# Ordering of the deferred h2 residual split against the router chain and the first expert's gather

A Trainium2 kernel in Tile, reviewed for correctness before it was run.

## The reference

~~~python
import math
import jax
import jax.numpy as jnp
from jax import lax
import numpy as np
D_MODEL = 2048
BATCH = 1
SEQ = 256
DEPTH = 1
CHUNK = 64
Q_BLOCK = 128
EPS = 1e-6
SB_HEADS = 4
HEAD_DIM = 128
SB_WIDTH = SB_HEADS * HEAD_DIM
FOX_HEADS = 4
FOX_WIDTH = FOX_HEADS * HEAD_DIM
SSM_HEAD_DIM = 64
SSM_HEADS = 16
SSM_INNER = SSM_HEADS * SSM_HEAD_DIM
SSM_GROUPS = 2
SSM_STATE = 128
CONV_WIDTH = 4
SSM_CONV_DIM = SSM_INNER + 2 * SSM_GROUPS * SSM_STATE
N_BRANCH = 3
IN_PROJ_SIZES = (SB_WIDTH, SB_WIDTH, SB_WIDTH,
                 FOX_WIDTH, FOX_WIDTH, FOX_WIDTH, FOX_HEADS,
                 SSM_INNER, SSM_CONV_DIM, SSM_HEADS,
                 N_BRANCH * D_MODEL)
IN_PROJ_WIDTH = sum(IN_PROJ_SIZES)
N_EXPERTS = 16
N_EXPERT_GROUPS = 4
EXPERTS_PER_GROUP = N_EXPERTS // N_EXPERT_GROUPS
TOPK_GROUPS = 1
TOP_K = 2
D_FF_EXPERT = 1024
kernel_name = 'hybrid_sb_fox_ssd_moe_encoder'
def rms_norm(x, gain):
    xf = x.astype(jnp.float32)
    y = xf * lax.rsqrt(jnp.mean(xf * xf, axis=-1, keepdims=True) + EPS)
    return (y * gain.astype(jnp.float32)).astype(x.dtype)
def split_heads(u, n_heads):
    b, s, _ = u.shape
    return u.reshape(b, s, n_heads, -1)
def query_blocks(u):
    b, s = u.shape[:2]
    u = u.reshape((b, s // Q_BLOCK, Q_BLOCK) + u.shape[2:])
    return jnp.moveaxis(u, 1, 0)
def merge_query_blocks(u):
    u = jnp.moveaxis(u, 0, 1)
    return u.reshape((u.shape[0], -1) + u.shape[3:])
def stick_breaking_attention(q, k, v):
    s_len, d = q.shape[1], q.shape[-1]
    scale = d ** -0.5
    k_pos = jnp.arange(s_len)
    def block(args):
        q_blk, blk = args
        q_pos = blk * Q_BLOCK + jnp.arange(Q_BLOCK)
        z = jnp.einsum('bqhd,bkhd->bhqk', q_blk, k).astype(jnp.float32) * scale
        past = k_pos[None, :] < q_pos[:, None]
        log_keep = jnp.where(past, jax.nn.log_sigmoid(-z), 0.0)
        suffix = lax.cumsum(log_keep, axis=3, reverse=True)
        between = jnp.concatenate([suffix[..., 1:], jnp.zeros_like(suffix[..., :1])], axis=-1)
        weight = jnp.where(past, jnp.exp(jax.nn.log_sigmoid(z) + between), 0.0)
        return jnp.einsum('bhqk,bkhd->bqhd', weight.astype(v.dtype), v)
    n_blk = s_len // Q_BLOCK
    out = lax.map(block, (query_blocks(q), jnp.arange(n_blk)))
    return merge_query_blocks(out)
def forgetting_attention(q, k, v, log_f):
    s_len, d = q.shape[1], q.shape[-1]
    scale = d ** -0.5
    k_pos = jnp.arange(s_len)
    f_cum = lax.cumsum(log_f.astype(jnp.float32), axis=1)
    f_key = jnp.swapaxes(f_cum, 1, 2)[:, :, None, :]
    def block(args):
        q_blk, fq_blk, blk = args
        q_pos = blk * Q_BLOCK + jnp.arange(Q_BLOCK)
        logits = (jnp.einsum('bqhd,bkhd->bhqk', q_blk, k).astype(jnp.float32) * scale
                  + jnp.swapaxes(fq_blk, 1, 2)[..., None] - f_key)
        mask = k_pos[None, :] <= q_pos[:, None]
        p = jax.nn.softmax(jnp.where(mask, logits, -jnp.inf), axis=-1)
        return jnp.einsum('bhqk,bkhd->bqhd', p.astype(v.dtype), v)
    n_blk = s_len // Q_BLOCK
    out = lax.map(block, (query_blocks(q), query_blocks(f_cum), jnp.arange(n_blk)))
    return merge_query_blocks(out)
def causal_depthwise_conv(u, w, bias):
    width, ch = w.shape
    out = lax.conv_general_dilated(u, w[:, None, :], window_strides=(1,),
                                   padding=[(width - 1, 0)],
                                   dimension_numbers=('NWC', 'WIO', 'NWC'),
                                   feature_group_count=ch)
    return out + bias
def ssd_chunked(x, dt, a, b_mat, c_mat):
    bsz, s_len, n_h, p = x.shape
    g, n = b_mat.shape[-2:]
    hg = n_h // g
    nc = s_len // CHUNK
    xc = (x * dt[..., None]).reshape(bsz, nc, CHUNK, g, hg, p)
    log_a = (dt * a).reshape(bsz, nc, CHUNK, g, hg)
    bc = b_mat.reshape(bsz, nc, CHUNK, g, n)
    cc = c_mat.reshape(bsz, nc, CHUNK, g, n)
    a_cum = lax.cumsum(log_a, axis=2)
    idx = jnp.arange(CHUNK)
    causal = (idx[:, None] >= idx[None, :])[:, :, None, None]
    seg = a_cum[:, :, :, None] - a_cum[:, :, None, :]
    decay = jnp.exp(jnp.where(causal, seg, -jnp.inf))
    cb = jnp.einsum('bclgn,bcsgn->bclsg', cc, bc)
    y_diag = jnp.einsum('bclsg,bclsgh,bcsghp->bclghp', cb, decay, xc)
    to_end = jnp.exp(a_cum[:, :, -1:] - a_cum)
    states = jnp.einsum('bclgn,bclgh,bclghp->bcghpn', bc, to_end, xc)
    chunk_decay = jnp.exp(a_cum[:, :, -1])
    def step(h, inp):
        st, dec = inp
        return h * dec[..., None, None] + st, h
    h0 = jnp.zeros_like(states[:, 0])
    _, h_in = lax.scan(step, h0, (jnp.moveaxis(states, 1, 0), jnp.moveaxis(chunk_decay, 1, 0)))
    h_in = jnp.moveaxis(h_in, 0, 1)
    y_off = jnp.einsum('bclgn,bcghpn,bclgh->bclghp', cc, h_in, jnp.exp(a_cum))
    return (y_diag + y_off).reshape(bsz, s_len, n_h, p)
def mamba2_mixer(z, xbc, dt_raw, conv_w, conv_b, dt_bias, a_log, d_skip, g_norm):
    b, s, _ = z.shape
    xbc = jax.nn.silu(causal_depthwise_conv(xbc, conv_w, conv_b))
    xs, b_mat, c_mat = jnp.split(xbc, [SSM_INNER, SSM_INNER + SSM_GROUPS * SSM_STATE], axis=-1)
    x_h = xs.reshape(b, s, SSM_HEADS, SSM_HEAD_DIM)
    dt = jax.nn.softplus((dt_raw + dt_bias).astype(jnp.float32))
    a = -jnp.exp(a_log.astype(jnp.float32))
    y = ssd_chunked(x_h, dt, a,
                    b_mat.reshape(b, s, SSM_GROUPS, SSM_STATE),
                    c_mat.reshape(b, s, SSM_GROUPS, SSM_STATE))
    y = y + d_skip.astype(jnp.float32)[:, None] * x_h
    y = y.reshape(b, s, SSM_INNER).astype(z.dtype)
    return rms_norm(y * jax.nn.silu(z), g_norm)
def grouped_moe(h, w_router, b_router, w_gate, w_up, w_down):
    b, s, d = h.shape
    t = h.reshape(b * s, d)
    n_tok = t.shape[0]
    affinity = jax.nn.sigmoid((t @ w_router).astype(jnp.float32))
    sel = (affinity + b_router.astype(jnp.float32)).reshape(n_tok, N_EXPERT_GROUPS, EXPERTS_PER_GROUP)
    group_score = lax.top_k(sel, 2)[0].sum(-1)
    _, g_idx = lax.top_k(group_score, TOPK_GROUPS)
    group_mask = jax.nn.one_hot(g_idx, N_EXPERT_GROUPS, dtype=jnp.float32).sum(1) > 0
    masked = jnp.where(group_mask[:, :, None], sel, -jnp.inf).reshape(n_tok, N_EXPERTS)
    _, e_idx = lax.top_k(masked, TOP_K)
    w_sel = jnp.take_along_axis(affinity, e_idx, axis=-1)
    w_sel = w_sel / jnp.sum(w_sel, axis=-1, keepdims=True)
    combine = jnp.sum(jax.nn.one_hot(e_idx, N_EXPERTS, dtype=jnp.float32) * w_sel[..., None], axis=1)
    combine = combine.astype(t.dtype)
    y = jnp.zeros_like(t)
    for e in range(N_EXPERTS):
        act = jax.nn.silu(t @ w_gate[e]) * (t @ w_up[e])
        y = y + combine[:, e:e + 1] * (act @ w_down[e])
    return y.reshape(b, s, d)
def setup_inputs(seed: int = 0) -> dict:
    key = jax.random.key(seed)
    ks = iter(jax.random.split(key, 40))
    L, D, E, F = DEPTH, D_MODEL, N_EXPERTS, D_FF_EXPERT
    def nrm(shape, scale):
        return jax.random.normal(next(ks), shape, jnp.float32) * scale
    x = nrm((BATCH, SEQ, D), 1.0)
    c = nrm((BATCH, D), 1.0)
    w_ada = nrm((L, D, 6 * D), 0.5 * D ** -0.5)
    b_ada = nrm((L, 6 * D), 0.02)
    g_norm_mix = 1.0 + nrm((L, D), 0.02)
    w_in = nrm((L, D, IN_PROJ_WIDTH), D ** -0.5)
    b_fgate = 3.0 + nrm((L, FOX_HEADS), 0.5)
    g_q_fox = 1.0 + nrm((L, HEAD_DIM), 0.02)
    g_k_fox = 1.0 + nrm((L, HEAD_DIM), 0.02)
    conv_w = nrm((L, CONV_WIDTH, SSM_CONV_DIM), CONV_WIDTH ** -0.5)
    conv_b = nrm((L, SSM_CONV_DIM), 0.02)
    dt0 = jnp.exp(jax.random.uniform(next(ks), (L, SSM_HEADS), jnp.float32,
                                     math.log(1e-3), math.log(1e-1)))
    dt_bias = dt0 + jnp.log(-jnp.expm1(-dt0))
    a_log = jnp.log(jax.random.uniform(next(ks), (L, SSM_HEADS), jnp.float32, 1.0, 16.0))
    d_skip = 1.0 + nrm((L, SSM_HEADS), 0.02)
    g_ssm_norm = 1.0 + nrm((L, SSM_INNER), 0.02)
    w_branch_sb = nrm((L, SB_WIDTH, D), SB_WIDTH ** -0.5)
    w_branch_fox = nrm((L, FOX_WIDTH, D), FOX_WIDTH ** -0.5)
    w_branch_ssm = nrm((L, SSM_INNER, D), SSM_INNER ** -0.5)
    w_out = nrm((L, D, D), D ** -0.5)
    g_norm_ffn = 1.0 + nrm((L, D), 0.02)
    w_router = nrm((D, E), D ** -0.5)
    b_router = nrm((E,), 0.01)
    w_e_gate = nrm((L, E, D, F), D ** -0.5)
    w_e_up = nrm((L, E, D, F), D ** -0.5)
    w_e_down = nrm((L, E, F, D), F ** -0.5)
    return {'x': x, 'c': c, 'w_ada': w_ada, 'b_ada': b_ada, 'g_norm_mix': g_norm_mix,
            'w_in': w_in, 'b_fgate': b_fgate, 'g_q_fox': g_q_fox, 'g_k_fox': g_k_fox,
            'conv_w': conv_w, 'conv_b': conv_b, 'dt_bias': dt_bias, 'a_log': a_log,
            'd_skip': d_skip, 'g_ssm_norm': g_ssm_norm, 'w_branch_sb': w_branch_sb,
            'w_branch_fox': w_branch_fox, 'w_branch_ssm': w_branch_ssm, 'w_out': w_out,
            'g_norm_ffn': g_norm_ffn, 'w_router': w_router, 'b_router': b_router,
            'w_e_gate': w_e_gate, 'w_e_up': w_e_up, 'w_e_down': w_e_down}
def reference(x, c, w_ada, b_ada, g_norm_mix, w_in, b_fgate, g_q_fox, g_k_fox,
              conv_w, conv_b, dt_bias, a_log, d_skip, g_ssm_norm, w_branch_sb,
              w_branch_fox, w_branch_ssm, w_out, g_norm_ffn, w_router, b_router,
              w_e_gate, w_e_up, w_e_down):
    b, s, d = x.shape
    offsets = []
    acc = 0
    for size in IN_PROJ_SIZES[:-1]:
        acc += size
        offsets.append(acc)
    cond = jax.nn.silu(c)
    for layer in range(DEPTH):
        mod = (cond @ w_ada[layer] + b_ada[layer])[:, None, :]
        shift_m, scale_m, gate_m, shift_f, scale_f, gate_f = jnp.split(mod, 6, axis=-1)
        h = rms_norm(x, g_norm_mix[layer]) * (1.0 + scale_m) + shift_m
        (sb_q, sb_k, sb_v, fx_q, fx_k, fx_v, fx_f,
         ssm_z, ssm_xbc, ssm_dt, gate_logits) = jnp.split(h @ w_in[layer], offsets, axis=-1)
        o_sb = stick_breaking_attention(split_heads(sb_q, SB_HEADS), split_heads(sb_k, SB_HEADS),
                                        split_heads(sb_v, SB_HEADS)).reshape(b, s, SB_WIDTH)
        log_f = jax.nn.log_sigmoid((fx_f + b_fgate[layer]).astype(jnp.float32))
        o_fox = forgetting_attention(rms_norm(split_heads(fx_q, FOX_HEADS), g_q_fox[layer]),
                                     rms_norm(split_heads(fx_k, FOX_HEADS), g_k_fox[layer]),
                                     split_heads(fx_v, FOX_HEADS), log_f).reshape(b, s, FOX_WIDTH)
        o_ssm = mamba2_mixer(ssm_z, ssm_xbc, ssm_dt, conv_w[layer], conv_b[layer],
                             dt_bias[layer], a_log[layer], d_skip[layer], g_ssm_norm[layer])
        gates = jax.nn.sigmoid(gate_logits).reshape(b, s, N_BRANCH, d)
        merged = (gates[:, :, 0] * (o_sb @ w_branch_sb[layer])
                  + gates[:, :, 1] * (o_fox @ w_branch_fox[layer])
                  + gates[:, :, 2] * (o_ssm @ w_branch_ssm[layer]))
        x = x + gate_m * (merged @ w_out[layer])
        h = rms_norm(x, g_norm_ffn[layer]) * (1.0 + scale_f) + shift_f
        x = x + gate_f * grouped_moe(h, w_router, b_router, w_e_gate[layer],
                                     w_e_up[layer], w_e_down[layer])
    return x
_drawn_inputs = setup_inputs
def setup_inputs(seed=0):
    import zlib
    import numpy as np
    out = dict(_drawn_inputs(seed))
    spreads = {}
    factors = {'g_norm_mix': 6.998,
     'b_fgate': 3.609,
     'g_q_fox': 8.0,
     'g_k_fox': 8.0,
     'conv_b': 27.495,
     'd_skip': 200.0,
     'g_ssm_norm': 33.844,
     'g_norm_ffn': 6.646,
     'b_router': 6.77}
    for name, (base, spread) in spreads.items():
        noise = np.random.default_rng([zlib.crc32(name.encode()), seed]).standard_normal(out[name].shape)
        drawn = base * np.exp(spread * noise) if base else spread * noise
        out[name] = jnp.asarray(drawn.astype(out[name].dtype))
    for name, factor in factors.items():
        out[name] = (out[name] * factor).astype(out[name].dtype)
    return out
~~~

## The kernel before

This version deadlocked:

~~~text
DeadlockException: Deadlock detected!
Tile wr_6823 (needed by I-6824, InstDMACopy from kernel.py::742) is waiting for a slot of tag 'wr' (without tag= or offset=, a tile's tag is its name) of pool 'wraw' (bufs=6); all of that tag's slots are held by wr_6570, wr_6581, wr_6587, wr_6593, wr_6599, wr_6605.
Tile wr_6863 (needed by I-6864, InstDMACopy from kernel.py::742) is waiting for a slot of tag 'wr' (without tag= or offset=, a tile's tag is its name) of pool 'wrawb' (bufs=1); all of that tag's slots are held by wr_6621.
Tile O_6615 (needed by I-6616, InstTensorTensor from kernel.py::880) is waiting for a slot of tag 'O' (without tag= or offset=, a tile's tag is its name) of pool 'constb' (bufs=1); all of that tag's slots are held by O_6405.
Tile mx_6470 (needed by I-6471, InstMatmult from kernel.py::930) is waiting for a slot of tag 'mx' (without tag= or offset=, a tile's tag is its name) of pool 'mxp' (bufs=2); all of that tag's slots are held by mx_6438, mx_6463.
Tile Or_6935 (needed by I-6936, InstTensorScalarPtr from kernel.py::886) is waiting for a slot of tag 'Or' (without tag= or offset=, a tile's tag is its name) of pool 'constb' (bufs=1); all of that tag's slots are held by Or_6617.
Tile wr_6879 (needed by I-6880, InstDMACopy from kernel.py::742) is waiting for a slot of tag 'wr' (without tag= or offset=, a tile's tag is its name) of pool 'wrawc' (bufs=1); all of that tag's slots are held by wr_6637.
[cut]
~~~

Parts that the change does not touch are left out, as marked.

~~~python
import math
from contextlib import ExitStack, contextmanager, nullcontext
import concourse.bass as bass
import concourse.tile as tile
from concourse import mybir
from concourse.masks import make_identity
from concourse._compat import with_exitstack
F32 = mybir.dt.float32
F32R = mybir.dt.float32r
BF16 = mybir.dt.bfloat16
U32 = mybir.dt.uint32
I32 = mybir.dt.int32
AF = mybir.ActivationFunctionType
ALU = mybir.AluOpType
AX = mybir.AxisListType
PSUM = bass.MemoryType.PSUM
DRAM = bass.MemoryType.DRAM
P = 128
D = 2048
KD = D // P
S = 256
NT = S // P
EPS = 1e-6
NH = 4
SSM_H = 16
SSM_I = 1024
CONV = 1536
NE = 16
FF = 1024
CAP = 64
C_SBQ, C_SBK, C_SBV = 0, 512, 1024
C_FXQ, C_FXK, C_FXV, C_FXF = 1536, 2048, 2560, 3072
C_Z, C_XBC, C_DT, C_GATE = 3076, 4100, 5636, 5652
SCALE = 128 ** -0.5
NEG = -1.0e30
ADA1 = 1.1
ADA2 = 0.85
NAT = 3
ROT2 = 12
GR = ((0, 4), (4, 8), (8, 16))
MODN = (2, 2, 4, 4, 4)
MODR = (1.0, 1.2)
NRAWC = 1
NRAW2 = 3
NM = 4
NRAWB = 1
NRAW = 6
# ... lines 48 to 54 left out
):
# ... lines 56 to 62 left out
    def open_pool(**kw):
        st = ctx.enter_context(ExitStack())
        return st, st.enter_context(tc.tile_pool(**kw))
    const = ctx.enter_context(tc.tile_pool(name="const", bufs=1, side="left"))
    wraw = ctx.enter_context(tc.tile_pool(name="wraw", bufs=NRAW, side="left"))
    wspl = ctx.enter_context(tc.tile_pool(name="wspl", bufs=3, side="left"))
# ... lines 69 to 71 left out
    ident = const.tile([P, P], F32)
    make_identity(nc, ident)
    ones = const.tile([P, P], F32)
    dve.memset(ones, 1.0)
    def tri(name, op, on, scale=1, width=P, dt=F32, pl=None, bufs=None):
        t = (pl or ui).tile([P, width], dt, name=name, bufs=bufs)
# ... lines 78 to 84 left out
    nones = ui.tile([P, P], F32)
    dve.memset(nones, -1.0)
    ogt = ui.tile([P, 2 * P], F32)
    dve.memset(ogt[:, 0:P], 1.0)
    dve.tensor_copy(ogt[:, P:2 * P], gt)
    negm = ui.tile([P, P], F32)
# ... lines 91 to 93 left out
    R_GS, R_CB, R_CW, R_GQ, R_GK = 32, 40, 52, 100, 101
    crow = pre.tile([KD, P], F32)
    sp.dma_start(out=crow, in_=c[0].rearrange("(k p) -> k p", p=P))
    rows = pre.tile([P, 2, P], F32)
# ... lines 98 to 106 left out
    colt = ui.tile([P, 2, P], F32)
    cols = colt[:, 0, :]
    def bcast_row(name, src, n):
        t = const.tile([P, n], F32, name=name)
# ... lines 111 to 117 left out
    iota = const.tile([P, 2 * CAP], F32)
    pool.iota(iota.rearrange("p (a s) -> p a s", s=CAP), pattern=[[0, 2], [1, CAP]], base=1,
              channel_multiplier=0, allow_small_or_imprecise_dtypes=True)
    ecnt = const.tile([P, NE], F32)
    pool.iota(ecnt, pattern=[[-1, NE]], base=NE, channel_multiplier=0,
              allow_small_or_imprecise_dtypes=True)
    id2 = const.tile([P, P], F32)
    for i in range(2):
        dve.tensor_tensor(id2[:, i * CAP:(i + 1) * CAP], ident[:, 0:CAP], ident[:, CAP:P], op=ALU.add)
    modT = const.tile([P, 2, KD], F32)
    badT = colt[:, 1, 0:2 * KD].rearrange("p (v k) -> p v k", k=KD)
    g1T = colt[:, 1, 2 * KD:3 * KD]
    cs = const.tile([P, KD], F32)
    scl_m = const.tile([P, KD], F32)
    dram = ctx.enter_context(tc.tile_pool(name="dram", bufs=1, space=DRAM))
    sumd = dram.tile([4, D], F32)
    rowd = dram.tile([4, D], F32)
    lately = [None] * 3
    @contextmanager
    def behind_lately():
        with tc.issue_after(lately[0].ins), tc.issue_after(lately[1].ins), tc.issue_after(lately[2].ins):
            yield
    def split_w(raw, n=1024):
        ws = wspl.tile([P, 2, 1024], F32R, name="ws")
# ... lines 142 to 148 left out
    def rsqrt(p, name, ms, n):
        v = p.tile([P, n], F32, name=name + "_v")
        rsqrt.first = dve.tensor_scalar(v, ms, EPS, None, op0=ALU.add)
        r = p.tile([P, n], F32, name=name + "_r")
        rsqrt.root = act.activation(r, v, AF.Sqrt)
        dve.reciprocal(r, r)
        u = p.tile([P, n], F32, name=name + "_u")
# ... lines 156 to 161 left out
    RAWNAME = {wspl: "ws"}
# ... lines 163 to 170 left out
    def raw_tile(pl=None):
# ... lines 172 to 174 left out
        t = pl.tile([P, 2048], F32, name=RAWNAME.get(pl, "wr"))
# ... lines 176 to 186 left out
    def mx():
        pl = mx_pools[nmx[0] % len(mx_pools)]
        nmx[0] += 1
        t = pl.tile([P, 512], F32, name="mx")
# ... lines 191 to 199 left out
    def ada_cols(c0, cn, acc, pl, behind):
        step = 1024 // cn
        nb, b0 = cn // P, c0 // P
        for k0 in range(0, KD, step):
# ... lines 204 to 208 left out
            for j in range(step):
                k = k0 + j
                after = behind.get(k)
                with tc.issue_after(after.ins) if after else nullcontext():
                    if k == 0:
                        dve.tensor_scalar(acc, w[:, j], cs[:, k:k + 1], None, op0=ALU.mult)
# ... lines 215 to 230 left out
    def ada_rest():
        for v in (2, 4, 3, 5):
            for q in range(2):
                ac = ad.tile([P, 1024], F32, name="acc_r", bufs=2)
# ... lines 235 to 244 left out
                for i in range(2):
                    red = ad.tile([P, 512], F32, name="red")
# ... lines 247 to 250 left out
            mr = ad.tile([KD, 3, P], F32, name="red")
# ... lines 252 to 271 left out
    ada_step = Every(ada_rest())
    def mm_tok(ps, xH, xL, kx, wH, wL, first, last, ts=range(NT)):
        for t in ts:
            o = ps[t] if isinstance(ps, list) else ps[:, t, :]
            a, b = xH[:, kx, t * P:(t + 1) * P], xL[:, kx, t * P:(t + 1) * P]
            pe.matmul(o, lhsT=a, rhs=wH, start=first, stop=False)
            pe.matmul(o, lhsT=a, rhs=wL, start=False, stop=False)
            lately[2] = pe.matmul(o, lhsT=b, rhs=wH, start=False, stop=last)
    def mm_ch(ps, nb, xH, xL, kx, wH, wL, first, last):
        for b in range(nb):
            o = ps[:, b, :]
            a, l = wH[:, b * P:(b + 1) * P], wL[:, b * P:(b + 1) * P]
            pe.matmul(o, lhsT=a, rhs=xH[:, kx, :], start=first and b % 2 == 0, stop=False,
                      skip_group_check=True)
            pe.matmul(o, lhsT=a, rhs=xL[:, kx, :], start=False, stop=False, skip_group_check=True)
            pe.matmul(o, lhsT=l, rhs=xH[:, kx, :], start=False, stop=last, skip_group_check=True)
    def as_mode(ps, mode):
        return ps if mode == "tok" else ps.rearrange("p t (b s) -> p (t b) s", s=S)
# ... lines 290 to 311 left out
    def dn_tile(pl):
        t = pl.tile([P, 2, 512], F32, name="dn")
# ... lines 314 to 322 left out
    hH = h_pool.tile([P, KD, S], F32R)
    hL = h_pool.tile([P, KD, S], F32R)
# ... lines 325 to 327 left out
    U = ui.tile([P, 12, S + 4], F32)
    z = ui.tile([P, NT, SSM_I], F32)
    pool.memset(U[:, :, 0:4], 0.0)
    fqT = fi.tile([P, NH, S], F32)
    fkT = fi.tile([P, NH, S], F32)
    fv = fi.tile([P, NT, 512], F32)
    qT = si.tile([P, NH, S], F32)
    kT = si.tile([P, NH, S], F32)
    v = si.tile([P, NT, 512], F32)
# ... lines 337 to 340 left out
    yT = pre.tile([P, KD, S], F32)
# ... lines 342 to 346 left out
    def modulation():
        k0 = 0
        for n in MODN:
            acc = pre.tile([P, 2, n * P], F32, name="acc", bufs=2)
# ... lines 351 to 360 left out
    xt = [araw.tile([P, D], F32, name="wr") for _ in range(NT)]
    for t in range(NT):
        sp.dma_start(out=xt[t], in_=x_v[:, t, :])
    msx = pre.tile([P, NT], F32)
    with tc.issue_after(silu.ins):
        for t in range(NT):
            act.activation(yT[:, 8 * t:8 * t + 8, :].rearrange("p k s -> p (k s)"), xt[t],
                           AF.Square, scale=D ** -0.5, accum_out=msx[:, t:t + 1])
    rx = rsqrt(pre, "rx", msx, NT)
    rx_first = rsqrt.first
    dg = U[:, 11, 4:S + 4].rearrange("p (t s) -> p t s", s=P)
    for t in range(NT):
# ... lines 373 to 406 left out
    NG = len(GR)
# ... lines 408 to 420 left out
    def out_tiles(n, k):
        op, out_pool = open_pool(name="out" + n, bufs=1, side="right")
        outps.append(op)
        oH[n] = out_pool.tile([P, k, S], F32R, name="oH" + n)
        oL[n] = out_pool.tile([P, k, S], F32R, name="oL" + n)
    out_tiles("sb", 4)
    sbp, sb = open_pool(name="sbp", bufs=1, side="right")
    Z = sb.tile([P, NH, 384], F32)
    sp_ = sb.tile([P, NH, 384], F32)
    ls = sb.tile([P, NH, 384], F32)
# ... lines 431 to 479 left out
    smT = fx.tile([P, S], F32)
# ... lines 481 to 485 left out
    sm = ui.tile([P, NT, 20], F32)
    smx = ui.tile([P, NT, 20], F32)
    smt = ui.tile([P, NT, 20], F32)
    smu = ui.tile([P, NT, 20], F32)
# ... lines 490 to 505 left out
    lf = ui.tile([P, NT, NH], F32)
    dve.tensor_scalar(lf, sm[:, :, 0:4], -1.0, None, op0=ALU.mult)
    dt_ = sm[:, :, 4:20]
    la = ui.tile([P, NT, SSM_H], F32)
    with tc.issue_after(sm_abs.ins):
        act.activation(alog_b, alog_b, AF.Exp)
    dve.scalar_tensor_tensor(la, dt_, -1.0,
                             alog_b.rearrange("p (o n) -> p o n", o=1).to_broadcast([P, NT, SSM_H]),
                             op0=ALU.mult, op1=ALU.mult)
    sq = fx.tile([P, NH, S], F32)
    gqs = const.tile([P, 1], F32)
    dve.tensor_scalar(gqs, cols[:, R_GQ:R_GQ + 1], SCALE, None, op0=ALU.mult)
    msq = fx.tile([P, 16], F32)
# ... lines 519 to 538 left out
    pT = fx.tile([P, NH, 384], F32)
    fst = fx.tile([P, NH, NT, 3], F32)
    rg0 = fx.tile([P, NH, P], F32)
    rg1 = fx.tile([P, NH, S], F32)
# ... lines 543 to 545 left out
    for h in range(NH):
        pr = fx.tile([P, 384], F32, name="pr", bufs=2)
# ... lines 548 to 572 left out
    for b in range(12):
        o = ss.tile([P, S], F32, name="cv", bufs=2)
# ... lines 575 to 581 left out
    xs = ss.tile([P, NT, SSM_I], F32)
    xdt = ss.tile([P, NT, SSM_I], F32)
# ... lines 584 to 594 left out
    cbm = ss.tile([P, 2, 384], F32)
# ... lines 596 to 607 left out
    for h8 in range(2):
        yp = [mx() for _ in range(NT)]
        for hh in range(8):
            h = h8 * 8 + hh
            R = ss.tile([P, 384], F32, name="R", bufs=2)
# ... lines 613 to 618 left out
            M = ss.tile([P, 384], F32, name="M", bufs=3)
# ... lines 620 to 630 left out
    msy = ss.tile([P, NT], F32)
# ... lines 632 to 655 left out
    def m_tile(shape, dt):
        t = mt_pool.tile(shape, dt, name="m")
# ... lines 658 to 661 left out
    for n in range(4):
        merged = mg.tile([P, NT, 512], F32)
        for i, (name, wb, kb) in enumerate(branches):
            ps = proj(C_GATE + i * D + n * 512, "tok", lambda: ada_step(ADA2))
            sg = mg.tile([P, NT, 512], F32, name="sg")
# ... lines 667 to 699 left out
    x2 = x2_pool.tile([P, NT, D], F32)
    h2p, h2_pool = open_pool(name="h2p", bufs=1, side="right")
    h2 = [h2_pool.tile([P, NT, D], BF16, name=f"h2{i}") for i in range(3)]
    fnp, fn = open_pool(name="fnp", bufs=2, side="right")
    r2 = constb.tile([P, NT], F32, name="r2c")
    ident_b = constb.tile([P, P], BF16)
    pool.tensor_copy(ident_b, ident)
    shT = constb.tile([P, KD], F32)
# ... lines 708 to 710 left out
    shsc = fn.tile([P, 2, KD], F32, bufs=1)
    wr = fn.tile([P, KD, NE], F32, bufs=1)
    act.dma_start(out=wr, in_=w_router.rearrange("(k p) e -> p k e", p=P))
    def router_prep():
        mr = fn.tile([KD, 2, P], F32, name="prep", bufs=1)
# ... lines 716 to 728 left out
        col = fn.tile([NE, P], F32, name="prep", bufs=1)
# ... lines 730 to 733 left out
    wrA = fn.tile([P, KD, NE], F32, bufs=1)
    shr = fn.tile([P, NE], F32, bufs=1)
# ... lines 736 to 741 left out
        sp.dma_start(out=t.rearrange("p (j n) -> p j n", j=j), in_=view)
        return t
    w_out_v = w_out[0].rearrange("(k p) n -> p k n", p=P)
    mss = fn.tile([P, NT, 4], F32, bufs=1)
    le_b = tri("le_b", ALU.is_ge, 1.0, width=2 * P, dt=BF16, pl=fn, bufs=1)
    warm = fn.tile([P, 1], F32, bufs=1)
    dve.memset(warm, 1.0)
    lgp = mx()
    for n in range(4):
        c0, c1 = n * 512, (n + 1) * 512
        gch = fn.tile([P, 2, 512], F32, bufs=1)
        row_bcast(gch[:, 0, :], 0, c0, c1)
        row_bcast(gch[:, 1, :], 2, c0, c1)
        ps = dn_tile(dn_pool)
        ps = [ps[:, 0, :], mx() if n == 3 else ps[:, 1, :]]
        for k0 in range(0, KD, 4):
            raw = load_w(w_out_v, k0, 4, c0, 512)
            if k0 + 4 < KD:
                i = k0 // 8
                mm_part(ps, "tok", raw, k0 % 8, 4, mH[i], mL[i], -8 * i, KD - 1 - 8 * i)
            else:
                ws = [split_w(raw[:, i * 1024:(i + 1) * 1024]) for i in range(2)]
                for t in range(NT):
                    for k in range(k0, KD):
                        j = (k - k0) % 2 * 512
                        wH, wL = [w[:, j:j + 512] for w in ws[(k - k0) // 2]]
                        mm_tok(ps, mH[1], mL[1], k - 8, wH, wL, False, k == KD - 1, (t,))
            if k0 == 4:
                sp.dma_start(out=x2[:, :, c0:c1], in_=x_v[:, :, c0:c1])
            if n == 0 and k0 == ROT2:
                rot[0] = [wraw] * NRAW + [wrawb] * NRAWB + [wrawc] * NRAWC + [wraw2] * NRAW2
            if n == 3 and k0 == KD - 4:
                rotate([wraw] * NRAW + [wrawb] * NRAWB + [wrawc] * NRAWC + [wraw2] * NRAW2 +
                       [mt_pool] * 2 + [wspl] * 3 + [mt_pool] * 2)
        if n == 0:
            with behind_lately():
                router_prep()
        if n == 3:
            act.activation(warm, warm, AF.Sqrt)
        def h2_first(t):
            vc = fn.tile([P, 512], F32, name="vc", bufs=2)
            dve.tensor_tensor(vc, x2[:, t, c0:c1], gch[:, 1, :], op=ALU.mult)
            act.copy(h2[0][:, t, c0:c1], vc)
            return vc
        def h2_rest(t, vc):
            dve.tensor_tensor(vc, vc, h2[0][:, t, c0:c1], op=ALU.subtract)
            act.copy(h2[1][:, t, c0:c1], vc)
            dve.tensor_tensor(h2[2][:, t, c0:c1], vc, h2[1][:, t, c0:c1], op=ALU.subtract)
        if n == 3:
            late_parts = []
        for t in range(NT):
            x2T = fn.tile([P, 4, P], F32, bufs=1)
            xc = x2[:, t, c0:c1]
            tmp = fn.tile([P, 512], F32, name="tmp", bufs=2)
            dve.tensor_tensor(tmp, ps[t], gch[:, 0, :], op=ALU.mult)
            dve.tensor_tensor(xc, xc, tmp, op=ALU.add)
            pst = mx()
            for b in range(4):
                pe.transpose(pst[:, b * P:(b + 1) * P], xc[:, b * P:(b + 1) * P], ident)
            act.activation(tmp, xc, AF.Square, scale=D ** -0.5, accum_out=mss[:, t, n:n + 1])
            cp = dve.tensor_copy if n == 3 and t == 1 else act.copy
            cp(x2T, pst.rearrange("p (k s) -> p k s", s=P))
            for b in range(4):
                k = n * 4 + b
                pe.matmul(lgp[0:NE, t * P:(t + 1) * P], lhsT=wrA[:, k, :], rhs=x2T[:, b, :],
                          start=k == 0 and t == 0, stop=k == KD - 1, skip_group_check=True)
        for t in range(NT):
            vc = h2_first(t)
            if n < 3:
                h2_rest(t, vc)
            else:
                late_parts.append(vc)
    ms2 = fn.tile([P, NT], F32)
    dve.tensor_reduce(ms2, mss, axis=AX.X, op=ALU.add)
    dve.tensor_copy(r2, rsqrt(fn, "r2", ms2, NT))
    with tc.issue_after(rsqrt.root.ins):
        act.activation(warm, warm, AF.Sigmoid)
    def b3(a, n):
        return a.rearrange("p (o n) -> p o n", o=1).to_broadcast([P, NT, n])
    def small(name, *shape, dt=F32, pl=fn):
        t = pl.tile([P] + list(shape), dt, name=name, bufs=1)
        return t
    lgs = fn.tile([NE, S], F32, name="tmp", bufs=2)
    dve.tensor_copy(lgs, lgp[0:NE, 0:S])
    lgp = mx()
    lg = lgp[:, 0:NT * NE].rearrange("p (t e) -> p t e", e=NE)
    for t in range(NT):
        pe.transpose(lg[:, t, :], lgs[:, t * P:(t + 1) * P], ident[0:NE, 0:NE])
    aff = small("aff", NT, NE)
    for t in range(NT):
        dve.scalar_tensor_tensor(aff[:, t, :], lg[:, t, :], r2[:, t:t + 1], shr, op0=ALU.mult,
                                 op1=ALU.add)
    sigm = act.activation(aff, aff, AF.Sigmoid)
    sel = small("sel", NT, NE)
    dve.tensor_tensor(sel, aff, b3(brt_b, NE), op=ALU.add)
    sg4 = sel.rearrange("p t (g i) -> p (t g) i", i=4)
    prs = small("prs", NT * 4, 6)
    dve.tensor_tensor(prs[:, :, 0:3], sg4[:, :, 0:3], sg4[:, :, 1:4], op=ALU.add)
    dve.tensor_tensor(prs[:, :, 3:5], sg4[:, :, 0:2], sg4[:, :, 2:4], op=ALU.add)
    dve.tensor_tensor(prs[:, :, 5:6], sg4[:, :, 0:1], sg4[:, :, 3:4], op=ALU.add)
    gs = small("gs", NT, 4)
    dve.tensor_reduce(gs.rearrange("p t g -> p (t g)"), prs, axis=AX.X, op=ALU.max)
    def per_t(fn_):
        for t in range(NT):
            i = fn_(t)
        return i
    m4, o4 = small("m4", NT, 2), small("o4", NT, 4)
    dve.tensor_reduce(m4[:, :, 0], gs, axis=AX.X, op=ALU.max)
    per_t(lambda t: dve.scalar_tensor_tensor(o4[:, t, :], gs[:, t, :], m4[:, t, 0:1], ecnt[:, 0:4],
                                             op0=ALU.is_equal, op1=ALU.mult))
    dve.tensor_reduce(m4[:, :, 1], o4, axis=AX.X, op=ALU.max)
    per_t(lambda t: dve.tensor_scalar(o4[:, t, :], o4[:, t, :], m4[:, t, 1:2], NEG, op0=ALU.is_lt,
                                      op1=ALU.mult))
    sel4 = sel.rearrange("p t (g i) -> p (t g) i", i=4)
    dve.tensor_tensor(sel4, sel4,
                      o4.rearrange("p t (g o) -> p (t g) o", o=1).to_broadcast([P, NT * 4, 4]),
                      op=ALU.add)
    m8, sc, sd = small("m8", NT, 8), small("sc", NT, NE), small("sd", NT, NE)
    asg = small("asg", NT, NE, dt=BF16)
    per_t(lambda t: dve.max(out=m8[:, t, :], in_=sel[:, t, :]))
    per_t(lambda t: dve.tensor_scalar(sc[:, t, :], sel[:, t, :], m8[:, t, 1:2], 2.0 * NE, op0=ALU.is_gt,
                                      op1=ALU.mult))
    per_t(lambda t: dve.scalar_tensor_tensor(sd[:, t, :], sel[:, t, :], m8[:, t, 1:2], ecnt,
                                             op0=ALU.is_ge, op1=ALU.mult))
    dve.tensor_tensor(sc, sc, sd, op=ALU.add)
    per_t(lambda t: dve.max(out=m8[:, t, :], in_=sc[:, t, :]))
    chosen = per_t(lambda t: dve.tensor_scalar(asg[:, t, :], sc[:, t, :], m8[:, t, 1:2], None,
                                               op0=ALU.is_ge))
    rkp = mx()
    rk = rkp[:, 0:NT * NE].rearrange("p (t e) -> p t e", e=NE)
    le = le_b[:, 0:P]
    pe.matmul(rk[:, 0, :], lhsT=le, rhs=asg[:, 0, :], start=True, stop=True)
    pe.matmul(rk[:, 1, :], lhsT=le, rhs=asg[:, 1, :], start=True, stop=False)
    pe.matmul(rk[:, 1, :], lhsT=le_b[:, P:2 * P], rhs=asg[:, 0, :], start=False, stop=True)
    rank = small("rank", NT, NE, pl=constb)
    dve.tensor_tensor(rank, rk, asg, op=ALU.mult)
    def one_hot(rke):
        O = constb.tile([P, NT, 2 * CAP], BF16, name="O")
        dve.tensor_tensor(O, iota.rearrange("p (o s) -> p o s", o=1).to_broadcast([P, NT, 2 * CAP]),
                          rke.to_broadcast([P, NT, 2 * CAP]), op=ALU.is_equal)
        return O
    def slot_scale(rke):
        Or = constb.tile([P, NT, CAP], F32, name="Or")
        for t in range(NT):
            slot_scale.last = dve.tensor_scalar(Or[:, t, :], iota[:, 0:CAP], rke[:, t, :], r2[:, t:t + 1],
                                                op0=ALU.is_equal, op1=ALU.mult)
        return Or
    O0, Or0 = one_hot(rank[:, :, 0:1]), slot_scale(rank[:, :, 0:1])
    cmb = small("cmb", NT, NE, pl=constb)
    dve.tensor_tensor(cmb, asg, aff, op=ALU.mult)
    wsum = small("wsum", NT)
    dve.tensor_reduce(wsum, cmb, axis=AX.X, op=ALU.add)
    dve.reciprocal(wsum, wsum)
    dve.tensor_tensor(cmb, cmb, wsum.rearrange("p (t o) -> p t o", o=1).to_broadcast([P, NT, NE]),
                      op=ALU.mult)
    cnp = mx()
    for t in range(NT):
        pe.matmul(cnp[:, 0:NE], lhsT=le_b[:, P:2 * P], rhs=asg[:, t, :], start=t == 0, stop=t == NT - 1)
    cn = small("cn", NE)
    xr_f = small("xr_f", NE + 1)
    dve.tensor_copy(cn, cnp[:, 0:NE])
    dve.tensor_scalar(xr_f[:, 0:NE], cn, float(CAP), None, op0=ALU.is_gt)
    for q in (2, 3):
        dve.scalar_tensor_tensor(xr_f[:, 0:NE], cn, float(q * CAP), xr_f[:, 0:NE], op0=ALU.is_gt,
                                 op1=ALU.add)
    dve.tensor_reduce(xr_f[:, NE:NE + 1], xr_f[:, 0:NE], axis=AX.X, op=ALU.max)
    xr_i = small("xr_i", NE + 1, dt=I32, pl=constb)
    dve.tensor_copy(xr_i, xr_f)
    fnp.close()
    mxbp.close()
    dn.close()
    ringp, ring_pool = open_pool(name="ring", bufs=3, space=PSUM)
    def mx2():
        t = mx_pool.tile([P, 512], F32, name="mx")
        return t
    moep, moe = open_pool(name="moep", bufs=2, side="right")
    def ring():
        t = ring_pool.tile([P, 2, 512], F32, name="ring")
        return t
    def gather(O, Or, X, kg=8):
        for g in range(KD // kg):
            ps = mx2()
            for kk in range(kg):
                k2, j = divmod(g * kg + kk, 2)
                o = ps[:, kk * CAP:(kk + 1) * CAP]
                i = 0
                for t in range(NT):
                    for part in h2:
                        pe.matmul(o, lhsT=part[:, t, k2 * 256 + j:(k2 + 1) * 256:2], rhs=O[:, t, 0:CAP],
                                  start=i == 0, stop=i == 5)
                        i += 1
            if g == 0:
                pr = mx2()
                for t in range(NT):
                    pe.matmul(pr[:, 0:CAP], lhsT=ones, rhs=Or[:, t, :], start=t == 0, stop=t == NT - 1)
                rB = moe.tile([P, 1, CAP], F32, name="rB", bufs=1)
                act.copy(rB[:, 0, :], pr[:, 0:CAP])
            ks = slice(g * kg, (g + 1) * kg)
            dve.tensor_tensor(X[:, ks, :], ps[:, 0:kg * CAP].rearrange("p (k s) -> p k s", s=CAP),
                              rB.to_broadcast([P, kg, CAP]), op=ALU.mult)
            gather.last = dve.tensor_tensor(
                X[:, ks, :], X[:, ks, :],
                shT[:, ks].rearrange("p (k o) -> p k o", o=1).to_broadcast([P, kg, CAP]), op=ALU.add)
            yield
    def x_tile():
        X = moe.tile([P, KD, CAP], F32, name="X", bufs=2)
        return X
    def scatter(O):
        ps = mx2()
        for t in range(NT):
            pe.matmul(ps[:, t * P:(t + 1) * P], lhsT=O[:, t, :], rhs=ident_b, start=True, stop=True)
        OT = moe.tile([P, S], F32R, name="OT", bufs=3)
        act.copy(OT, ps[:, 0:S])
        return OT
    soon, todo = [], []
    def between():
        for jobs in (soon, todo):
            if jobs:
                return jobs.pop(0)()
    def pair(acc, cc, lhs, k, rhs, last):
        for j in range(2):
            pe.matmul(acc[j * CAP:(j + 1) * CAP, cc, :], lhsT=lhs[:, k + j, :], rhs=rhs[j],
                      start=k == 0, stop=k == last)
    def drain():
        while soon:
            between()
    def unit(lhs, view, nk2):
        acc = ring()
        for k2 in range(nk2):
            raw = load_e(view(k2))
            for cc in range(2):
                pair(acc, cc, lhs, 2 * k2, [raw[:, j * 1024 + cc * 512:j * 1024 + (cc + 1) * 512]
                                            for j in range(2)], 2 * nk2 - 2)
            between()
        return acc
    def hidden(acc):
        raw = moe.tile([P, 1024], F32, name="graw", bufs=1)
        act.copy(raw, acc.rearrange("p a b -> p (a b)"))
        def rest():
            ps = mx2()
            for b in range(8):
                pe.matmul(ps[:, b * CAP:(b + 1) * CAP], lhsT=raw[:, b * P:(b + 1) * P], rhs=id2[:, 0:CAP],
                          start=True, stop=True)
            return ps.rearrange("p (k s) -> p k s", s=CAP)
        return rest
    def gate_unit(wg, X):
        rest = hidden(unit(X, lambda k2: wg[:, k2], 8))
        sg = moe.tile([P, 8, CAP], F32, name="sgt", bufs=1)
        soon.insert(0, lambda: act.activation(sg, rest(), AF.Silu))
        return sg
    def up_unit(wu, X, sg):
        rest = hidden(unit(X, lambda k2: wu[:, k2], 8))
        A = moe.tile([P, 8, CAP], F32, name="A", bufs=1)
        soon.insert(0, lambda: dve.tensor_tensor(A, rest(), sg, op=ALU.mult))
        return A
    def flush():
        while soon or todo:
            between()
    def down_unit(wd, A):
        ys = []
        for hf in range(2):
            acc = unit(A, lambda k2: wd[:, k2, :, hf * 1024:(hf + 1) * 1024], 4)
            y = moe.tile([P, 1024], F32, name="graw", bufs=1)
            dve.tensor_tensor(y, acc.rearrange("p a b -> p (a b)"), late[0][:, hf * 1024:(hf + 1) * 1024],
                              op=ALU.mult)
            yp = late[1].tile([P, 2, 1024], F32R, name="y", bufs=2)
            split_to(yp[:, 0, :], yp[:, 1, :], y)
            ys.append(yp)
        return ys
    def combine_part(OT, cme, parts, n, t):
        cl = slice(n * 512, (n + 1) * 512)
        ps = mx2()
        for i, y in enumerate(parts):
            pe.matmul(ps, lhsT=OT[:, t * P:(t + 1) * P], rhs=y, start=i == 0, stop=i == len(parts) - 1)
        dve.scalar_tensor_tensor(x2[:, t, cl], ps, cme[:, t, :], x2[:, t, cl], op0=ALU.mult, op1=ALU.add)
    def combine(OT, cme, ys):
        for n in range(4):
            parts = [ys[n // 2][:, i, n % 2 * 512:(n % 2 + 1) * 512] for i in range(2)]
            for t in range(NT):
                todo.append(lambda n=n, t=t, parts=parts: combine_part(OT, cme, parts, n, t))
    state = {}
    def prepare(e, kg=8):
        rke = rank[:, :, e:e + 1]
        X = x_tile()
        state[e] = [X, None]
        O, Or = (one_hot(rke), slot_scale(rke)) if e else (O0, Or0)
        parts = gather(O, Or, X, kg)
        def weights():
            state[e][1] = scatter(O)
        return [lambda: next(parts, 0)] * (KD // kg) + [weights]
    jobs = prepare(0, 4)
    jobs[0]()
    first = gather.last
    jobs[1]()
    with tc.issue_after(first.ins), tc.issue_after(sigm.ins):
        for t in range(NT):
            h2_rest(t, late_parts[t])
    soon += jobs[2:]
    sg = gate_unit(wg_v[0], state[0][0])
    for e in range(NE - 1):
        soon += prepare(e + 1)
        A = up_unit(wu_v[e], state[e][0], sg)
        if e == 0:
            rotate([pl for pl in rot[0] if pl is not wraw2])
            wr2p.close()
            latep, lt = open_pool(name="latep", bufs=1, side="left")
            late.append(lt.tile([P, D], F32, name="gfB"))
            late.append(lt)
            row_bcast(late[0], 3, 0, D)
        sg = gate_unit(wg_v[e + 1], state[e + 1][0])
        assert len(soon) == 1
        combine(state[e][1], cmb[:, :, e:e + 1], down_unit(wd_v[e], A))
    A, OT = up_unit(wu_v[NE - 1], state[NE - 1][0], sg), state[NE - 1][1]
    while todo:
        todo.pop(0)()
    flush()
    OT, cme = OT.bitcast(F32), cmb[:, :, NE - 1:NE]
    y_last = late[1].tile([P, D], F32, name="y", bufs=2)
    wl_v = w_e_down[0, NE - 1].rearrange("(b p) n -> p b n", p=P)
    def give_out(n):
        cl = slice(n * 512, (n + 1) * 512)
        for t in range(NT):
            combine_part(OT, cme, [y_last[:, cl]], n, t)
            act.dma_start(out=out_v[:, t, cl], in_=x2[:, t, cl])
    for n in range(4):
        cl = slice(n * 512, (n + 1) * 512)
        acc = ring()
        for b0 in (0, 4):
            raw = load_e(wl_v[:, b0:b0 + 4, cl], 4)
            for b in (0, 2):
                pair(acc, 0, A, b0 + b, [raw[:, (b + j) * 512:(b + j + 1) * 512] for j in range(2)], 6)
            if n and b0 == 0:
                give_out(n - 1)
        dve.tensor_tensor(y_last[:, cl], acc[:, 0, :], late[0][:, cl], op=ALU.mult)
    give_out(3)
    with tc.If(nc.values_load(xr_i[0:1, NE:NE + 1], min_val=0, max_val=3) > 0):
        with tc.For_i(0, NE) as ev:
            nr = nc.values_load(xr_i[0:1, bass.ds(ev, 1)], min_val=0, max_val=3)
            rke = moe.tile([P, NT, 1], F32, bufs=1)
            cme = moe.tile([P, NT, 1], F32, bufs=1)
            dve.tensor_copy(rke, rank[:, :, bass.ds(ev, 1)])
            dve.tensor_copy(cme, cmb[:, :, bass.ds(ev, 1)])
            with tc.For_i(0, nr):
                dve.tensor_scalar(rke, rke, -float(CAP), None, op0=ALU.add)
                O, X = one_hot(rke), x_tile()
                OT = scatter(O)
                list(gather(O, slot_scale(rke), X))
                sg = gate_unit(wg_v[bass.ds(ev, 1)][0], X)
                flush()
                A = up_unit(wu_v[bass.ds(ev, 1)][0], X, sg)
                flush()
                combine(OT, cme, down_unit(wd_v[bass.ds(ev, 1)][0], A))
                flush()
        sp.dma_start(out=out_v, in_=x2)
_INS = ["x", "c", "w_ada", "b_ada", "g_norm_mix", "w_in", "b_fgate", "g_q_fox", "g_k_fox", "conv_w",
        "conv_b", "dt_bias", "a_log", "d_skip", "g_ssm_norm", "w_branch_sb", "w_branch_fox",
        "w_branch_ssm", "w_out", "g_norm_ffn", "w_router", "b_router", "w_e_gate", "w_e_up",
        "w_e_down"]
def kernel(**inputs):
    import numpy as _np
    import concourse.bacc as _bacc
    import concourse.tile as _tile
    from concourse.bass_utils import run_bass_kernel_spmd as _run
    nc = _bacc.Bacc("TRN2", target_bir_lowering=False, num_devices=1)
    arrays, args = {}, []
    for name in _INS:
        a = _np.ascontiguousarray(inputs[name])
        arrays[f"in_{name}_dram"] = a
        args.append(nc.dram_tensor(f"in_{name}_dram", a.shape, mybir.dt.from_np(a.dtype),
                                   kind="ExternalInput").ap())
    args.append(nc.dram_tensor("out_0_dram", (1, S, D), F32, kind="ExternalOutput").ap())
    with _tile.TileContext(nc) as tc:
        kernel_body(tc, *args)
    r = _run(nc, [arrays], core_ids=[0])
    return r.results[0]["out_0_dram"]
~~~

## The change

The last column chunk's second and third bf16 parts of `h2` are deferred so that they stay off the router's critical path. This version drops the edge that held both deferred splits behind the first gather group's result. Token tile 0's split becomes free filler work. Token tile 1's split is queued behind the last instruction of the expert-0 slot scale on VectorE and behind the router sigmoid on ScalarE.

~~~diff
--- before.py
+++ after.py
@@ -938,9 +938,9 @@
                 act.copy(rB[:, 0, :], pr[:, 0:CAP])
             ks = slice(g * kg, (g + 1) * kg)
             dve.tensor_tensor(X[:, ks, :], ps[:, 0:kg * CAP].rearrange("p (k s) -> p k s", s=CAP),
                               rB.to_broadcast([P, kg, CAP]), op=ALU.mult)
-            gather.last = dve.tensor_tensor(
+            dve.tensor_tensor(
                 X[:, ks, :], X[:, ks, :],
                 shT[:, ks].rearrange("p (k o) -> p k o", o=1).to_broadcast([P, kg, CAP]), op=ALU.add)
             yield
     def x_tile():
@@ -1030,13 +1030,12 @@
             state[e][1] = scatter(O)
         return [lambda: next(parts, 0)] * (KD // kg) + [weights]
     jobs = prepare(0, 4)
     jobs[0]()
-    first = gather.last
     jobs[1]()
-    with tc.issue_after(first.ins), tc.issue_after(sigm.ins):
-        for t in range(NT):
-            h2_rest(t, late_parts[t])
+    h2_rest(0, late_parts[0])
+    with tc.issue_after(slot_scale.last.ins), tc.issue_after(sigm.ins):
+        h2_rest(1, late_parts[1])
     soon += jobs[2:]
     sg = gate_unit(wg_v[0], state[0][0])
     for e in range(NE - 1):
         soon += prepare(e + 1)
~~~

## The check

The check is the build for the chip, then a run in the instruction-level simulator with its race detector on. The run must end, and the outputs must be finite and agree with the reference within bounds. The ways it can end:

A. it passes
B. a data race: two accesses to the same memory (SBUF, PSUM or DRAM) that nothing orders, a PSUM bank conflict among them
C. a semaphore race: a wait that different increments can meet, or an increment or clear that is not ordered with a wait and can change what the wait sees
D. deadlock or hang: instructions wait on each other for ever, whether the build finds the cycle, the simulator stops, or the run times out
E. NaN or inf turns up in an output or on the way
F. wrong values: finite, but they differ from the reference by more than the check allows
G. a read of memory that was never written or still holds another tile's data, or an access out of bounds
H. the build refuses the kernel: no space, an operand or instruction that the hardware rules do not allow, or a check of the builder such as low-precision accumulation
I. the chip stops the program with an error

## The review, before the run

**The earlier deadlock, and whether the cycle is cut.** The tile numbers in the message follow `gather`.
- `mx_6438` is group 0's `ps`. Its 24 matmuls are 6439 to 6462.
- `mx_6463` is `pr`, with two matmuls. Then come `rB` (6466), its `act.copy` (6467) and two VectorE ops (6468, 6469).
- `mx_6470` is group 1's `ps`.

Both `mx` slots stay held only if 6467 cannot issue. Its input is ready, so the blocked thing is `rB`, a tile of `moe`.

`moe` opens on the right side just after `fnp.close()`. The two `vc` tiles in `late_parts` belong to `fn` and are read by `h2_rest` after that close. The old edge put `h2_rest` behind `gather.last` (6469), which needs `rB`. The cycle was `rB`, release of `vc`, `h2_rest`, 6469, `rB`.

The new edges go to `slot_scale.last` and `sigm`. `prepare(0, 4)` takes `(O0, Or0)`, so `slot_scale` has run only once by then, before `fnp.close()`. `slot_scale.last` is therefore Or0's second `tensor_scalar`. It reads `rank`, `r2` and `iota`, and writes `constb`; nothing in that path touches `moe`. `pr`'s matmuls read Or0 and had a slot in the old run, so that instruction was reachable. `h2_rest(0)` has no edge. Neither call writes a new tile. The cycle is cut.

**Lifetime of `vc` (least trusted).** It is used after its pool closes. If the release ignored later accessors, `moe` tiles would overwrite it. The old deadlock is evidence that the release does wait for them, because nothing else explains a blocked `rB`. The tag has `bufs=2`; n = 3 takes two tiles and none follows.

**WAR on `h2[1]` and `h2[2]`.** `jobs[0]` and `jobs[1]` are traced before `h2_rest` and read k2 = 0..3, columns 0..1023. `h2_rest` writes columns 1536..2047. With region tracking there is no edge. With whole-tile tracking, the write would wait for group 1, which waits for an `mx` slot, and the cycle would return. That is the main remaining route to D.

**RAW for group 3.** It reads columns 1536..2047 and is `jobs[3]`, queued by `soon += jobs[2:]` after both `h2_rest` calls. The order is right.

**Closure variables.** `h2_rest` reads `c0, c1` from the body. After the n loop they are 1536 and 2048, and nothing shown reassigns them before the calls.

**X against the gate unit.** Groups 0 and 1 fill k = 0..7. The `between()` after k2 = 0 traces group 2, and after k2 = 1 group 3. `pair` reads k = 8 at k2 = 4. Every read is traced after its write.

**Job counts.** Three jobs remain for the first gate unit, which makes eight `between()` calls. `gate_unit` then leaves one entry. `prepare(1)` adds three, and `up_unit` consumes all four and leaves one. After `gate_unit` one is left again, so `assert len(soon) == 1` holds.

**PSUM.** `ring` takes 3 × 2 banks and `mxp` takes 2, eight in all. Each gather sub-block finishes its six matmuls before the next `start`, so clearing the bank's written bits does no harm, under the accumulation rule of the Trainium skill's "PSUM — Partial Sum Buffer".

**Engine order.** The block's VectorE ops get the edge to `slot_scale.last` and its ScalarE copy gets the one to `sigm`. Both targets precede it in trace order. Data dependencies on `vc` and `h2[0]` are tracked as before.

**Removed name.** `gather.last` has no other use in the code after `gather`. `slot_scale.last` was already set.

**Numerics.** The three-part split computes the same values; only issue order changes. The routing path is untouched. The version before never ran to an output, so a small doubt about values stays.

Chances: A 0.82, B 0.02, C 0.01, D 0.08, E 0.01, F 0.03, G 0.02, H 0.01, I 0.00.

Forecast: A

## The result

The version passed the check. It also gave the right result on a Trainium2 chip.

## Why

**The cycle that had to go.** In code order: the two `vc` tiles of the last column chunk are written; `fnp.close()` runs; `moe` opens on the right side; `jobs[0]` traces group 0 of expert 0's gather; `jobs[1]` traces group 1; then `h2_rest`, the last reader of `vc`, is traced.

The deadlock message fits this numbering. `mx_6438` is group 0's `ps`, followed by 24 matmuls. `mx_6463` is `pr`, followed by two. `rB` is 6466, its `act.copy` 6467, and the two VectorE ops are 6468 and 6469. `mx_6470` opens group 1.

Tile `Or_6617`, expert 1's, held the only `Or` slot. So Or0 had been released and both `pr` matmuls had been scheduled. What still held `mx_6463` was I-6467, which writes `rB`, a tile of `moe`.

The first write into `moe` waits for `h2_rest`, which stands later in the code, because `vc` belongs to the closed pool `fn`. In the old version `h2_rest` waited for `first`, I-6469, earlier in the code, and I-6469 needs `rB`. That closes the loop.

**What cut it.** The change takes away the edge to `first` for both tokens. Token 1 now follows `slot_scale.last` and still follows `sigm`. At that point `slot_scale.last` is Or0's second `tensor_scalar`, since `(one_hot(rke), slot_scale(rke)) if e else (O0, Or0)` makes no second call for expert 0. It reads `iota`, `rank` and `r2` and writes a `constb` tile. `sigm` works on `aff`, in `fn`. Neither needs `moe`.

Token 1's `sigm` edge is in both versions and the new one builds, so that edge alone was not the cause. An edge to any instruction that needs `rB` or `X` would bring the loop back (not run).

**Writes to `h2` behind earlier reads.** Groups 0 and 1 read columns 0 to 1023. `h2_rest` writes 1536 to 2047. If those had been ordered as a whole tile, `h2_rest` would have waited for group 1 and so for `mx_6470`, and the loop would have remained. The clean build speaks against that.

**Reads behind the deferred writes.** Columns 1536 to 2047 are first gathered by `jobs[3]`, queued by `soon += jobs[2:]` after both calls. With `prepare(0, 8)`, `jobs[1]` would have covered columns 1024 to 2047 and read `h2[1]` and `h2[2]` before any write to their last chunk (not run).

**`vc` after its pool closes.** The passing run shows the data survived: with the race detector on, nothing in `moe` overwrote it early.

**Counts.** Three jobs are left for the first gate unit. Its eight `between()` calls empty them, and `gate_unit` leaves one with `soon.insert`. `prepare(1)` adds three, `up_unit` uses all four and leaves one, and the next gate unit uses that one and leaves one, so `assert len(soon) == 1` holds.

**Not settled.** The message is cut and shows no line for `rB` or `X`, so the wait on `fn`'s space is inferred. `X`, first written at 6468, is also in `moe`, and whether it too had to wait for the freed space is not shown. No run separates dropping token 0's edges from replacing token 1's. Nothing shows whether the overflow branch under `tc.If` was taken.

## On a chip

The router picks experts by comparisons such as `op0=ALU.is_ge` on values that passed through ScalarE's Sigmoid. The Trainium skill's "ScalarE: Activation LUTs" says that the Sigmoid table is built to an error budget of 40 ULP. How the simulator evaluates that function is not shown; the one chip run reported came out right.

## The review in hindsight

The forecast was right. The deciding step was to rebuild the old cycle from the tile numbers, "The cycle was `rB`, release of `vc`, `h2_rest`, 6469, `rB`", and then to show that the new target, `slot_scale.last`, does not touch `moe`. The operands of `sigm`, whose edge the old version already had, were not traced there.

Two supports were thinner than stated. "`pr`'s matmuls read Or0 and had a slot in the old run, so that instruction was reachable" rests on a slot that is given at the first write. That shows the t = 0 matmul alone, and `slot_scale.last` is the t = 1 half. The line saying that `Or_6617` held the single `Or` slot proves more, because Or0 must have been released by then.

"Nothing else explains a blocked `rB`" was strong for a message that is cut and never names `rB`.

The review's main route back to D, whole-tile ordering on `h2`, was sensibly left open and was settled only by the build.

## What to carry to other kernels

When an instruction that reads a tile of a closed pool is deferred, list what its ordering edges wait for, and check that none of it needs a tile of the pool that took over the space. When such an edge is moved, find which instruction the name holds at that trace point and follow its operands back. Check also that every read of the deferred output is traced after the deferred write. In a deadlock message, a slot that has already passed to a later tile tells which instructions had been scheduled.
